# A change to a kernel

A Trainium2 kernel in Tile. Each change is traced through the code before it is run; then its result is given, and at the end why.

## The inputs

From the reference program:

~~~python
D_MODEL = 2048
BATCH = 1
SEQ = 1024
DEPTH = 1
ATTN_HEAD_DIM = 64
ATTN_WIDTH = D_MODEL // 2
ATTN_HEADS = ATTN_WIDTH // ATTN_HEAD_DIM
ATTN_KV_HEADS = ATTN_HEADS // 4
ATTN_GROUP = ATTN_HEADS // ATTN_KV_HEADS
ATTN_KV_COLS = ATTN_KV_HEADS * ATTN_HEAD_DIM
WINDOW = 128
BLOCK = 128
HALO = -(-WINDOW // BLOCK)
N_BUCKETS = 32
MAX_DISTANCE = 128
RET_WIDTH = D_MODEL - ATTN_WIDTH
RET_HEADS = 8
RET_VAL_DIM = RET_WIDTH // RET_HEADS
RET_KEY_DIM = RET_VAL_DIM // 2
RET_QK_COLS = RET_HEADS * RET_KEY_DIM
CHUNK = 128
ROPE_BASE = 10000.0
MIX_WIDTH = ATTN_WIDTH + RET_WIDTH
SPLIT_SIZES = (ATTN_WIDTH, ATTN_KV_COLS, ATTN_KV_COLS, ATTN_WIDTH,
               RET_QK_COLS, RET_QK_COLS, RET_WIDTH, RET_WIDTH)
IN_WIDTH = sum(SPLIT_SIZES)
EPS = 1e-6
kernel_name = 'hymba_swa_retention_block'
_drawn_inputs = setup_inputs
def setup_inputs(seed: int = 0) -> dict:
    key = jax.random.key(seed)
    ks = jax.random.split(key, 12)
    f32 = jnp.float32
    x = jax.random.normal(ks[0], (BATCH, SEQ, D_MODEL), f32)
    norm_w = 1.0 + 0.02 * jax.random.normal(ks[1], (DEPTH, D_MODEL), f32)
    w_in = jax.random.normal(ks[2], (DEPTH, D_MODEL, IN_WIDTH), f32) * D_MODEL ** -0.5
    attn_sink = 0.5 * jax.random.normal(ks[3], (DEPTH, ATTN_HEADS), f32)
    rel_bias = 0.1 * jax.random.normal(ks[4], (N_BUCKETS, ATTN_HEADS), f32)
    attn_out_norm_w = 1.0 + 0.02 * jax.random.normal(ks[5], (DEPTH, ATTN_WIDTH), f32)
    scales = jnp.log(2.0 ** (5.0 + jnp.arange(RET_HEADS, dtype=f32)) - 1.0)
    ret_decay_fwd = scales[None] + 0.05 * jax.random.normal(ks[6], (DEPTH, RET_HEADS), f32)
    ret_decay_bwd = scales[None] + 0.05 * jax.random.normal(ks[7], (DEPTH, RET_HEADS), f32)
    ret_gn_w = 1.0 + 0.02 * jax.random.normal(ks[8], (DEPTH, RET_WIDTH), f32)
    w_out = jax.random.normal(ks[9], (DEPTH, MIX_WIDTH, D_MODEL), f32) * MIX_WIDTH ** -0.5
    final_norm_w = 1.0 + 0.02 * jax.random.normal(ks[10], (D_MODEL,), f32)
    return {'x': x, 'norm_w': norm_w, 'w_in': w_in, 'attn_sink': attn_sink,
            'rel_bias': rel_bias, 'attn_out_norm_w': attn_out_norm_w,
            'ret_decay_fwd': ret_decay_fwd, 'ret_decay_bwd': ret_decay_bwd,
            'ret_gn_w': ret_gn_w, 'w_out': w_out, 'final_norm_w': final_norm_w}
def setup_inputs(seed=0):
    import zlib
    import numpy as np
    out = dict(_drawn_inputs(seed))
    spreads = {}
    factors = {'attn_sink': 8.0, 'attn_out_norm_w': 7.398, 'ret_gn_w': 8.0, 'final_norm_w': 2.863}
    for name, (base, spread) in spreads.items():
        noise = np.random.default_rng([zlib.crc32(name.encode()), seed]).standard_normal(out[name].shape)
        drawn = base * np.exp(spread * noise) if base else spread * noise
        out[name] = __import__('jax').numpy.asarray(drawn.astype(out[name].dtype))
    for name, factor in factors.items():
        out[name] = (out[name] * factor).astype(out[name].dtype)
    return out
~~~

## The kernel

This version passes the check below. Parts that the changes do not touch are left out, as marked.

~~~python
from collections import deque
from contextlib import ExitStack
import concourse.bass as bass
import concourse.tile as tile
from concourse import mybir
from concourse._compat import with_exitstack
from concourse.masks import make_identity
F32 = mybir.dt.float32
F32R = mybir.dt.float32r
AF = mybir.ActivationFunctionType
ALU = mybir.AluOpType
PSUM = bass.MemoryType.PSUM
DRAM = bass.MemoryType.DRAM
S, D, E = 1024, 2048, 5632
NK = D // 128
NT = S // 128
EPS = 1e-6
ATT, RET = 0, 1024
NT2 = 6
STD = [("ka", 0), ("va", 0), ("qa", 0), ("qa", 1), ("qa", 2), ("qa", 3)]
FAST = [("qk", 0), ("vr", 0), ("gr", 0), ("qk", 1), ("ga", 0), ("vr", 1), ("gr", 1), ("ga", 1)]
FAST += [("qk", 2), ("vr", 2), ("ga", 2), ("gr", 2), ("qk", 3), ("vr", 3), ("ga", 3), ("gr", 3)]
HALF = [[[0, 1, 2, 3], [8, 9, 10, 11]], [[4, 5, 6, 7], [12, 13, 14, 15]]]
PLACE = {kk: (half, y, j) for half in range(2) for y in range(2) for j, kk in enumerate(HALF[half][y])}
NO = 16
NS, NF = len(STD), len(FAST)
W_STD = 8 * NS
W_ALL = W_STD + 4 * NF
@with_exitstack
def hybrid_block(ctx: ExitStack, tc: tile.TileContext, a: dict, out: bass.AP):
    nc = tc.nc
    ctx.enter_context(tc.manual_schedule(engines={mybir.EngineType.Pool}))
    V, A, G, T, SP = nc.vector, nc.scalar, nc.gpsimd, nc.tensor, nc.sync
    dram = ctx.enter_context(tc.tile_pool(name="dram", bufs=1, space=DRAM))
    gd = dram.tile([2048, S], F32, name="gd")
    md = dram.tile([2048, S], F32, name="md")
    mpd = dram.tile([8, 128, 2, S], F32, name="mpd")
    kd = dram.tile([256, S], F32, name="kd")
    vd = dram.tile([4, 128, 8, 64], F32, name="vd")
    br = dram.tile([16, 512], F32, name="br")
    bd = dram.tile([16, 128, 512], F32, name="bd")
    dd = dram.tile([8, 128, 128], F32, name="dd")
    qdd = dram.tile([4, 128, 2, 128], F32, name="qdd")
    rbd = dram.tile([128, S], F32, name="rbd")
    qsd = dram.tile([8, 2, 128, S], F32, name="qsd")
    cd = dram.tile([28, 128, 512], F32, name="cd")
    xd = dram.tile([16, 128, 512], F32, name="xd")
    yd = dram.tile([NF, 4, 128, 512], F32, name="yd")
    xm = dram.tile([2, 2, 8, 128, 512], F32, name="xm")
    wc = dram.tile([4, 28, 128, 512], F32, name="wc")
    yo = dram.tile([8, 4, 128, 512], F32, name="yo")
    rqk = dram.tile([4, 2, 128, S], F32, name="rqk")
    vrd = dram.tile([4, 128, 8, 256], F32, name="vrd")
    cp = ctx.enter_context(tc.tile_pool(name="const", bufs=1))
    hp = ctx.enter_context(tc.tile_pool(name="h", bufs=1))
    wp = ctx.enter_context(tc.tile_pool(name="w", bufs=1))
    com = ctx.enter_context(tc.tile_pool(name="com", bufs=1))
    ps = ctx.enter_context(tc.tile_pool(name="ps", bufs=1, space=PSUM))
    ph_ctx = ctx.enter_context(ExitStack())
    stp = ph_ctx.enter_context(tc.tile_pool(name="start", bufs=1))
    cnt = [0]
    phase = [stp]
    def nm(p):
        cnt[0] += 1
        return f"{p}{cnt[0]}"
    rows = {}
    def new_row(r, dt=F32R):
        rows[r] = hp.tile([128, 1024], dt, tag=f"h{r}", name=nm(f"h{r}_"), bufs=1)
        return rows[r]
    ident = cp.tile([128, 128], F32, name="ident")
    nw = cp.tile([128, NK], F32, name="nw")
    ew = cp.tile([128, 16], F32, name="ew")
    nsink = cp.tile([128, 16], F32, name="nsink")
    sink = cp.tile([128, 16], F32, name="sink")
    kdec = cp.tile([128, 16], F32, name="kdec")
    cdec = cp.tile([128, 16], F32, name="cdec")
    rcol = cp.tile([128, 8], F32, name="rcol")
    mhalf = cp.tile([128, 8], F32, name="mhalf")
    ones = cp.tile([128, 2], F32, name="ones")
    pend, given, serial = deque(), {}, {}
    def out_of(pool, shape, dt, tag, bufs):
        n = given[tag] = given.get(tag, -1) + 1
        last = max((k for k, x in enumerate(pend) if x[2][0] == tag and x[2][1] <= n - bufs), default=-1)
        for _ in range(last + 1):
            pend.popleft()[1]()
        t = pool.tile(shape, dt, tag=tag, name=nm(tag + "_"), bufs=bufs)
        serial[t.name] = (tag, n)
        return t
    def store(dst, src, t, then=None, delay=7):
        def go():
            SP.dma_start(dst, src)
            if then is not None:
                then()
        pend.append((pt[0] + delay, go, serial[t.name]))
    def store_now(dst, src, then=None):
        A.dma_start(dst, src)
        if then is not None:
            then()
    def held(t, bufs):
        tag, n = serial[t.name]
        return t
    def flush(everything=False):
        while pend and (everything or pend[0][0] <= pt[0]):
            pend.popleft()[1]()
    def t2(dt=F32):
        return out_of(com, [128, 512], dt, "t2", NT2)
    def et_(tag):
        return out_of(com, [128, 512], F32, tag, 3 if tag == "e2" else 2)
    def rt(dt):
        return wp.tile([128, 512], dt, tag="r", name=nm("r"), bufs=8)
    def wpair(i):
        return w_high(), w_low()
    def w_high():
        return wp.tile([128, 512], F32R, tag="wh", name=nm("wh"), bufs=3)
    def w_low():
        return wp.tile([128, 512], F32R, tag="wl", name=nm("wl"), bufs=3)
    def small(k, tag, bufs=1):
        return phase[0].tile([128, k], F32, tag=tag, name=nm(tag), bufs=bufs)
    def psum(tag, bufs):
        return ps.tile([128, 512], F32, tag=tag, name=nm("ps" + tag), bufs=bufs)
    def pS():
        return psum("ST", 3)
    def pT():
        return psum("ST", 3)
    def pO():
        return psum("O", 1)
    def pM():
        return [psum("Ma", 2), psum("Ma", 2), psum("Mb", 2), psum("Mb", 2)]
    def tt(eng, o, x, y, op):
        eng.tensor_tensor(o, x, y, op)
    def stt(eng, o, x, s, y, op0, op1):
        eng.scalar_tensor_tensor(o, x, s, y, op0, op1)
    def split(o_hi, o_lo, x, eng=None):
        A.copy(o_hi, x)
        tt(eng or V, o_lo, x, o_hi.bitcast(F32), ALU.subtract)
    def rsqrt_small(v, k, tag, bufs=1):
        y = small(k, tag + "y", bufs)
        t = small(k, tag + "t", bufs)
        tt(G, y, v, mhalf[:, :k], ALU.pow)
        newton(t, v, y)
        return y, t
    def newton(t, v, y):
        tt(V, t, v, y, ALU.mult)
        tt(V, t, t, y, ALU.mult)
        V.tensor_scalar(t, t, -0.5, 1.5, ALU.mult, ALU.add)
    def col_to_rows(col, dst):
        for h in range(2):
            p = pS()
            for i in range(4):
# ... lines 150 to 157 left out
                )
            A.copy(dst[h], p)
    wraw, wsp = {}, {}
    n_w = [W_STD]
    def w_src(i):
        if i >= W_STD:
            return a["w_half"][i - W_STD]
        u, j = divmod(i, 8)
        return a["w_in"][8 * u + (j + 7) % 8 if u == NS - 1 else i]
    def w_load(i):
        if i < n_w[0] and i not in wraw and i not in wsp:
            if i < W_STD:
                r = et_("e11")
            else:
                r = rt(F32)
            SP.dma_start(r, w_src(i))
            wraw[i] = r
    def w_split(i):
        if i < n_w[0] and i not in wsp:
            hi, lo = wpair(i)
            split(hi, lo, wraw.pop(i), G)
            wsp[i] = (hi, lo)
    jobs, aux, post = deque(), deque(), deque()
    step = [0]
    done = set()
    def pump(queue, n):
        while queue and n > 0:
            g, wait = queue[0]
            if wait is not None:
# ... lines 187 to 214 left out
    def drain(queue, until):
        while until not in done:
            if not queue:
                flush(True)
                if until is None or until in done:
                    return
            g, _ = queue[0]
            try:
                queue[0] = (g, next(g))
            except StopIteration:
                queue.popleft()
    xraw, xrest = {}, {}
    def t4():
        return out_of(stp, [128, 1024], F32, "t4", 5)
    def x_load(k):
        if k < NK:
            xraw[k] = t4()
            if k:
                SP.dma_start(xraw[k], a["xT"][k])
            else:
                for z in range(2):
                    SP.dma_start(xraw[k][:, 512 * z : 512 * z + 512], a["xT"][k][:, 512 * z : 512 * z + 512])
    def hx(k, part, c0, c1):
        if k < 14:
            return rows[2 * k + part][:, c0:c1]
        z = c0 // 512
        return xrest[k, part, z][:, c0 - 512 * z : c1 - 512 * z]
    def x_split(k):
        if k < NK:
            r = xraw.pop(k)
            n = nw[:, k : k + 1]
            if k >= 14:
                for z in range(2):
                    for part in range(2):
                        xrest[k, part, z] = rt(F32R)
            for z in (0, 512) if k == 0 or k >= 14 else (0,):
                z1 = z + 512 if k == 0 or k >= 14 else 1024
                hi, lo, x = hx(k, 0, z, z1), hx(k, 1, z, z1), r[:, z:z1]
                if k:
                    A.activation(hi, x, AF.Copy, scale=n)
                else:
                    V.tensor_scalar(hi, x, n, None, ALU.mult)
                stt(V, lo, x, n, hi.bitcast(F32), ALU.mult, ALU.subtract)
    rb = []
    def setup():
        make_identity(nc, ident)
        SP.dma_start(ew, a["ew"])
        sb = a["attn_sink"]
        SP.dma_start(sink, bass.AP(tensor=sb.tensor, offset=sb.offset, ap=[[0, 128], [1, 16]]))
        G.memset(mhalf, -0.5)
        V.tensor_scalar(nsink, sink, -1.0, None, ALU.mult)
        yield
    def bias_rows():
        oh = t2()
        SP.dma_start(oh[0:33, :], a["onehot"])
        ra = small(16, "ra")
# ... lines 271 to 274 left out
        T.matmul(p[:16, :], ra[0:33, :], oh[0:33, :], start=True, stop=True)
        bt = t2()
        V.tensor_copy(bt[:16, :], p[:16, :])
        store(br, bt[:16, :], bt, lambda: done.add("rows"), 1)
        yield
    def bias_copies(g):
        yield ready("rows")
        for h in range(4 * g, 4 * g + 4):
            r = t2()
            b0 = br[h : h + 1, 0:512]
            SP.dma_start(r, bass.AP(tensor=b0.tensor, offset=b0.offset, ap=[[0, 128], [1, 512]]))
            yield
            yield
            store(bd[h], r, r, (lambda: done.add(("bias", g))) if h % 4 == 3 else None, 9)
            yield
    def sumsq():
        ssq = small(16, "ssq")
        tiles = {}
# ... lines 293 to 310 left out
        for _ in range(7):
            yield
        rb.extend(et_("e12") for _ in range(2))
        col_to_rows(rcol, rb)
        done.add("rb")
        apace[0] = 2.7
        yield
    def decay():
# ... lines 319 to 345 left out
        V.tensor_scalar(lg, dc, 0.0, None, ALU.min)
        tt(V, lg, lg, acc, ALU.subtract)
        yield
        A.activation(cdec, lg[:, :16], AF.Exp, scale=128.0)
# ... lines 350 to 357 left out
        for h in range(8):
            t = t2()
            o = t[:, 0:128]
            V.tensor_scalar(o, ab[:, 0:128], lg[:, h : h + 1], None, ALU.mult)
            stt(V, o, ab[:, 128:256], lg[:, 8 + h : 9 + h], o, ALU.mult, ALU.add)
            A.activation(o, o, AF.Exp)
            V.tensor_scalar(o, o, 0.125, None, ALU.mult)
            store(dd[h], o, t)
            if h % 2:
                yield
        for p in range(4):
            t = t2()
            o = t[:, 0:256]
            A.activation(o[:, 0:128], ab[:, 256:384], AF.Exp, scale=lg[:, 16 + p : 17 + p])
            A.activation(o[:, 128:256], ab[:, 384:512], AF.Exp, scale=lg[:, 20 + p : 21 + p])
            store(qdd[p], o.rearrange("p (d i) -> p d i", d=2), t, (lambda: done.add("decay")) if p == 3 else None)
            if p % 2:
                yield
    def combine():
        loaded = {}
        def load(j):
            loaded[j] = [t4() for _ in range(2)]
            for y in range(2):
                SP.dma_start(loaded[j][y], a["xT"][4 * y + j])
        load(0)
        yield
        load(1)
        yield
        for j in range(4):
            b = []
            for y in range(2):
                k = 4 * y + j
                for z in range(2):
                    b.append(loaded[j][y][:, 512 * z : 512 * z + 512])
                    stt(V, b[-1], b[-1], nw[:, k : k + 1], rb[z], ALU.mult, ALU.mult)
                yield
            b11, b12, b21, b22 = b
            for p, x, y in ((0, b11, 0), (6, b22, 1), (1, b21, 1)):
                store(cd[4 * p + j], x, loaded[j][y])
            def less(p, x, y):
                c = out_of(stp, [128, 512], F32, "crow", 8)
                tt(V, c, x, y, ALU.subtract)
                store(cd[4 * p + j], c, c)
                return c
            c1 = less(3, b12, b11)
            yield
            c2 = less(2, b22, c1)
            yield
            less(4, b22, b12)
            yield
            less(5, b21, c2)
            if j + 2 < 4:
                load(j + 2)
            yield
    def normalise_rest():
        loaded = {}
        for i in range(8 + 2):
            if i < 8:
                loaded[i] = t4()
                SP.dma_start(loaded[i], a["xT"][8 + i])
            yield
            if i >= 2:
                x = loaded.pop(i - 2)
                for z in range(2):
                    y = x[:, 512 * z : 512 * z + 512]
                    stt(V, y, y, nw[:, 6 + i : 7 + i], rb[z], ALU.mult, ALU.mult)
                    store(xd[2 * (i - 2) + z], y, x)
                yield
    def k_post(tiles):
        while "rb" not in done:
            yield
        for b, t in enumerate(tiles):
            et, hf = b // 2, b % 2
            stt(V, t, t, 0.125, rb[hf], ALU.mult, ALU.mult)
            store(kd[128 * et : 128 * et + 128, 512 * hf : 512 * hf + 512], t, t)
            yield
    def q_post(i, tiles):
        for b, t in enumerate(tiles):
            et, hf = b // 2, b % 2
            for part in range(2):
                x = t2(F32R)
                if part == 0:
                    A.copy(x, t)
                    hi = x
                else:
                    tt(V, x, t, hi.bitcast(F32), ALU.subtract)
                last = (lambda: done.add(("qa", i))) if b == 3 and part else None
                store(qsd[2 * i + et, part, :, 512 * hf : 512 * hf + 512], x.bitcast(F32), x, last, 10)
            yield
    acc = [None]
    def attn_job(g):
        att = phase[0]
        def k4(dt):
            return att.tile([128, 1024], dt, tag="k4", name=nm("k4_"), bufs=3)
        kh, kl, vs = k4(F32R), k4(F32R), k4(F32R)
        bias, qj, P, PT, st = {}, {}, {}, {}, {}
        def load_bias(h):
            bias[h] = att.tile([128, 384], F32, tag="bias", name=nm("bias"), bufs=3)
            b0 = bd[4 * g + h : 4 * g + h + 1, 0:1, 127:128]
            SP.dma_start(bias[h], bass.AP(tensor=b0.tensor, offset=b0.offset, ap=[[511, 128], [1, 384]]))
        def q_load(b2):
            pr, n = divmod(2 * b2, 8)
            q = att.tile([128, 2, 256], F32R, tag="qj", name=nm("qj"), bufs=2)
            for part in range(2):
                src = qsd[2 * g + pr, part, :, 128 * n : 128 * n + 256]
                SP.dma_start(q[64 * part : 64 * part + 64].bitcast(F32), src.rearrange("(c d) t -> d c t", c=2))
            qj[b2] = q
        load_bias(0)
        load_bias(1)
        q_load(0)
        for d2 in range(2):
            SP.dma_start(kl[64 * d2 : 64 * d2 + 64, :].bitcast(F32), kd[64 * g : 64 * g + 64, :])
        vs3 = vs.rearrange("p (t d) -> p t d", d=128)
        SP.dma_start(vs3[:, :, 64:128].bitcast(F32), vd[g])
        for _ in range(4):
            yield
        vr3 = vs3[:, :, 64:128].bitcast(F32)
        for hf in range(2):
            sl = slice(512 * hf, 512 * hf + 512)
            A.copy(kh[:, sl], kl[:, sl].bitcast(F32))
        A.copy(vs3[:, :, 0:64], vr3)
        yield
        for hf in range(2):
            sl = slice(512 * hf, 512 * hf + 512)
            tt(V, kl[:, sl], kl[:, sl].bitcast(F32), kh[:, sl].bitcast(F32), ALU.subtract)
        tt(V, vs3[:, :, 64:128], vr3, vs3[:, :, 0:64].bitcast(F32), ALU.subtract)
        def normalise(b):
            n = b % 8
            W = 128 * (min(n + 2, 8) - max(n - 1, 0))
            sums = st.pop(b)[1]
            V.reciprocal(sums, sums)
            x, y = P[2 * b], P[2 * b + 1]
            V.tensor_scalar(x[:, :W], x[:, :W], sums[:, 0:1], None, ALU.mult)
            A.activation(y[:, :W], y[:, :W], AF.Copy, scale=sums[:, 1:2])
        yield
        for t in range(32 + 8):
            if t >= 6 and t % 2 == 0 and (t - 6) // 2 < 16:
                b = (t - 6) // 2
                pr, n = divmod(b, 8)
                m0, m1 = max(n - 1, 0), min(n + 2, 8)
                hi, lo = PT.pop(b)
                o = pO()
                for i in range(m1 - m0):
                    T.matmul(o[:, :256], vs3[:, m0 + i, :], hi[:, i, :, :], start=(i == 0), stop=False)
                    T.matmul(o[:, :256], vs3[:, m0 + i, :], lo[:, i, :, :], start=False, stop=(i == m1 - m0 - 1))
                u = out_of(att, [128, 2, 128], F32, "u", 2)
                A.copy(u.rearrange("p h q -> p (h q)"), o[:, :256])
                last = (lambda: done.add(("attn", g))) if b == 15 else None
                store_now(mpd[2 * g + pr, :, :, 128 * n : 128 * n + 128], u, last)
            if t >= 4 and t - 4 < 32:
                j = t - 4
# ... lines 509 to 516 left out
                if c == 0:
                    PT[b] = tuple(
                        att.tile([128, 3, 2, 128], F32R, tag=w, name=nm(w), bufs=1) for w in ("PTh", "PTl")
                    )
                hi, lo = PT[b]
                p3 = p.rearrange("p (k q) -> p k q", q=128)[:, :nk, :]
                A.copy(hi[:, :nk, c, :], p3)
                tt(V, lo[:, :nk, c, :], p3, hi[:, :nk, c, :].bitcast(F32), ALU.subtract)
            if t < 32:
                b, c = divmod(t, 2)
# ... lines 527 to 537 left out
                x = att.tile([128, 388], F32, tag="P", name=nm("P"), bufs=4)
# ... lines 539 to 546 left out
                )
                if c == 0 and b:
                    normalise(b - 1)
                if t in (4, 16):
                    load_bias(2 if t == 4 else 3)
                if t % 4 == 1 and t + 3 < 32:
                    q_load(t // 4 + 1)
            if t == 32:
                normalise(15)
            yield
    def attn_sum(g):
        for _ in range(5):
            yield
        for kk in (2 * g, 2 * g + 1):
            for hf in range(2):
                sl = slice(512 * hf, 512 * hf + 512)
                x, y = t2(), t2()
                for part, z in ((0, x), (1, y)):
                    SP.dma_start(z, mpd[kk, 64 * part : 64 * part + 64, :, sl].rearrange("d h t -> (d h) t"))
                for _ in range(6):
                    yield
                tt(V, x, x, y, ALU.add)
                last = (lambda: done.add(("sum", g))) if kk % 2 and hf else None
                store(md[128 * kk : 128 * kk + 128, sl], x, x, last, 12)
                if kk:
                    A.activation(y, x, AF.Square)
# ... lines 573 to 576 left out
    def attn_norm():
# ... lines 578 to 587 left out
        for _ in range(5):
            yield
        rA = phase[0].tile([128, 1024], F32, tag="k4", name="rA", bufs=3)
        col_to_rows(y, [rA[:, 0:512], rA[:, 512:1024]])
        SP.dma_start(rbd, rA)
        done.add("attn_norm")
        yield
    def mixed(kk, hf):
        half, y, j = PLACE[kk]
        return xm[half, y, 4 * hf : 4 * hf + 4, :, 128 * j : 128 * j + 128].rearrange("b p t -> p b t")
    fetched = {}
    def ret_job(p):
        rp = phase[0]
        def r4(tag):
            return rp.tile([128, 1024], F32, tag=tag, name=nm(tag), bufs=1)
        def fetch(p, which):
# ... lines 604 to 606 left out
            if which == "rk":
# ... lines 608 to 610 left out
                t["dt"] = rp.tile([128, 2, 128], F32, tag="dt", name=nm("dt"))
                SP.dma_start(t["dt"], dd[2 * p : 2 * p + 2].rearrange("h j i -> j h i"))
                t["qd"] = rp.tile([128, 2, 128], F32, tag="qd", name=nm("qd"))
                SP.dma_start(t["qd"], qdd[p])
            else:
                t["vt"] = rp.tile([128, 8, 256], F32, tag="vt", name=nm("vt"))
# ... lines 617 to 623 left out
        def ahead(which):
            if p < 3 and ("qk", p + 1) in done and (which == "rk" or ("vr", p + 1) in done):
                fetch(p + 1, which)
        kT, SD, ST, QS, O = {}, {}, {}, {}, {}
        kcol = kdec.rearrange("p (d h) -> p h d", d=2)[:, 2 * p : 2 * p + 2, :]
        def k_tr(h):
            q = pT()
            for c in range(4):
                T.transpose(q[:, 128 * c : 128 * c + 128], rk[:, 512 * h + 128 * c : 512 * h + 128 * c + 128], ident)
            kT[h] = r4("kT")
            dst = kT[h].rearrange("p (c a d x) -> p c a d x", c=4, a=2, d=2)
            src = q.rearrange("p (c a x) -> p c a x", c=4, a=2)
            for ah in range(2):
                for d in range(2):
                    A.activation(dst[:, :, ah, d, :], src[:, :, ah, :], AF.Copy, scale=kcol[:, ah, d : d + 1])
        def s_t(ah, h):
# ... lines 640 to 646 left out
            sd = rp.tile([128, 4, 128], F32, tag="sd", name=nm("sd"), bufs=2)
            SD[ah, h] = sd
            return lambda: tt(
                V, sd, q.rearrange("p (c i) -> p c i", c=4), dt[:, ah : ah + 1, :].to_broadcast([128, 4, 128]), ALU.mult
            )
        def vsl(c8, ah):
            return vt[:, c8, 128 * ah : 128 * ah + 128]
        def kv(ah, h):
            q = pS()
            k4 = kT[h].rearrange("p (c a x) -> p c a x", c=4, a=2)
            for c in range(4):
                T.matmul(
                    q[:, 128 * c : 128 * c + 128], k4[:, c, ah, :], vsl(4 * h + c, ah),
                    start=(c == 0), stop=True, skip_group_check=True,
                )
            return lambda: scan(ah, h, q)
        def scan(ah, h, q):
            if h == 0:
# ... lines 665 to 683 left out
        def q_dec(ah, h):
            x = rp.tile([128, 512], F32, tag="qs", name=nm("qs"))
            src = rq[64 * ah : 64 * ah + 64, 512 * h : 512 * h + 512].rearrange("p (c i) -> p c i", c=4)
            for d in range(2):
                tt(G if d else V, x[64 * d : 64 * d + 64, :].rearrange("p (c i) -> p c i", c=4), src,
                   qd[64 * ah : 64 * ah + 64, d : d + 1, :].to_broadcast([64, 4, 128]), ALU.mult)
            QS[ah, h] = x
        def o_mm(ah, h, part):
            if part == 0:
                O[ah, h] = pO()
            o = O[ah, h]
            for c in (0, 1) if part == 0 else (2, 3):
                n = 4 * h + c
                T.matmul(o[:, 128 * c : 128 * c + 128], SD[ah, h][:, c, :], vsl(n, ah),
# ... lines 698 to 700 left out
            if part == 1:
                on = rp.tile([128, 4, 128], F32, tag="on", name=nm("on"), bufs=2)
                A.copy(on.rearrange("p c d -> p (c d)"), o)
                return lambda: spread(ah, h, on)
        def spread(ah, h, on):
            if True:
# ... lines 707 to 717 left out
        def o_fin(ah, h):
            on, mv2, v, y = O[ah, h]
            t = small(4, "bnt", 2)
            newton(t, v, y)
            tt(V, y, y, t, ALU.mult)
            stt(V, t, mv2[:, :, 0], -1.0, y, ALU.mult, ALU.mult)
            O[ah, h] = (on, t, y)
        def o_norm(ah, h):
            on, t, y = O[ah, h]
            for c in range(4):
                A.activation(on[:, c, :], on[:, c, :], AF.Identity, bias=t[:, c : c + 1], scale=y[:, c : c + 1])
            assert ("gr", p) in done
            e0 = RET + 128 * (2 * p + ah)
            so = t2()
            SP.dma_start(so, gd[e0 : e0 + 128, 512 * h : 512 * h + 512])
            O[ah, h] = (on, so)
        def o_tr(ah, h):
            on, so = O.pop((ah, h))
            q = pT()
            for c in range(4):
                T.transpose(q[:, 128 * c : 128 * c + 128], on[:, c, :], ident)
            e0 = RET + 128 * (2 * p + ah)
            last = (lambda: done.add(("ret", p))) if (ah, h) == (1, 1) else None
            def gated():
                kk = 8 + 2 * p + ah
                stt(V, so, so, ew[:, kk : kk + 1], q, ALU.mult, ALU.mult)
                store(mixed(8 + 2 * p + ah, h), so.rearrange("p (b t) -> p b t", b=4), so, last)
            return gated
        now = []
# ... lines 747 to 797 left out
    def spare(n):
        return rows[16 + n // 2][:, 512 * (n % 2) : 512 * (n % 2) + 512]
    def planned(plan):
        t0 = pt[0]
        for at, _, f, args in sorted(((x[0], n, x[1], x[2:]) for n, x in enumerate(plan)), key=lambda x: x[:2]):
            if pt[0] < t0 + at:
                yield lambda: pt[0] >= t0 + at
            f(*args)
        yield
    def attention_rows(i):
        for n in range(4):
            x = gated[i, n] = spare(16 + (4 * i + n) % 6)
            kk, hf = 2 * i + n // 2, n % 2
            SP.dma_start(x, md[128 * kk : 128 * kk + 128, 512 * hf : 512 * hf + 512])
    gated = {}
    def attention_gates(i, tiles):
        plan = []
        def silu(t):
            A.activation(t, t, AF.Silu)
        def keep(kk, hf, x):
            SP.dma_start(mixed(kk, hf), x.rearrange("p (b t) -> p b t", b=4))
            done.add(("mix", kk, hf))
        for n, t in enumerate(tiles):
            kk, hf, x = 2 * i + n // 2, n % 2, gated[i, n]
# ... lines 822 to 828 left out
    def w_row(st, y, z, j):
        return a["w_out"][((2 * st + y) * 2 + z) * 4 + j]
    def w_copies():
        plan = []
        for n in range(48):
            st, k = divmod(n, 12)
            p, j = (0, 1, 6)[k // 4], k % 4
            plan.append((8 * n, SP.dma_start, wc[st, 4 * p + j], w_row(st, p != 0, p == 6, j)))
        yield from planned(plan)
    def w_combine():
        plan = []
        def load(st, j, x, n):
            SP.dma_start(x[n], w_row(st, n // 2, n % 2, j))
        def less(x, n, m):
            tt(G, x[m], x[n], x[m], ALU.subtract)
        def less_to(x, n, m):
            tt(G, x[n], x[n], x[m], ALU.subtract)
        def keep(st, p, j, x):
            SP.dma_start(wc[st, 4 * p + j], x)
# ... lines 848 to 859 left out
        yield from planned(plan)
        done.add("wc")
    def evac(u, b, p, st):
        kind, i = STD[u]
        hf = b % 2
        d = t2()
        if kind == "va":
            for z in range(2):
# ... lines 868 to 873 left out
            for z in range(2):
                store(
                    vd[:, :, 2 * b + z, :].rearrange("g p d -> p g d"),
                    d[:, 256 * z : 256 * z + 256].rearrange("p (g d) -> p g d", g=4), d,
                )
        elif kind == "ka":
            (V.tensor_copy if b % 2 else A.copy)(d, p)
        else:
            tt(V, d, p, rb[hf], ALU.mult)
        st.append(d)
    todo, parts, rgap, rnext = deque(), deque(), [2.4], [0]
    def row_load(key, r, src):
        lo = new_row(r)[:, 512:1024].bitcast(F32)
        SP.dma_start(lo, src)
    def row_high(key, r, src):
        A.copy(rows[r][:, 0:512], rows[r][:, 512:1024].bitcast(F32))
    def row_low(key, r, src):
        hi, lo = rows[r][:, 0:512], rows[r][:, 512:1024]
        tt(V, lo, lo.bitcast(F32), hi.bitcast(F32), ALU.subtract)
        done.add(key)
    def rows_tick():
        if todo and pt[0] >= max(todo[0][0], rnext[0]):
            rnext[0] = max(rnext[0], pt[0] - 1) + rgap[0]
            x = todo.popleft()[1:]
            row_load(*x)
            parts.append((pt[0] + 10, row_high, *x))
        for n in range(2):
            if parts and pt[0] >= parts[0][0]:
                _, f, *x = parts.popleft()
                f(*x)
                if f is row_high:
                    parts.append((pt[0] + 2, row_low, *x))
                    at = sorted(parts, key=lambda y: y[0])
                    parts.clear()
                    parts.extend(at)
    def rows_done(keys):
        for key in keys:
            while key not in done:
                if todo:
                    todo[0] = (0, *todo[0][1:])
                rnext[0] = 0
                if parts:
                    parts[0] = (0, *parts[0][1:])
                rows_tick()
# ... lines 918 to 927 left out
    G.memset(ones, 1.0)
    A.copy(ones[:, 0:1], ones[:, 1:2])
    w_split(0)
    x_split(0)
# ... lines 932 to 940 left out
    def ready(*names):
        return lambda: all(n in done for n in names)
    def attention(g):
        if g == 1:
            pace[0] = 2.45
        yield ready(("qa", g), ("bias", g), "att")
        yield from attn_job(g)
    def after(gen, *names):
        yield ready(*names)
        assert all(n in done for n in names), names
        yield from gen
    for g in range(4):
# ... lines 953 to 956 left out
    def raw_room(q, which):
        if q < top[0]:
            for x in which:
                raws[q, x] = rt(F32)
    def raw_load(q, x):
        if q < NF:
            SP.dma_start(raws[q, x], a["w_fast"][q, x])
        elif q < top[0]:
            o = q - NF
            drain(jobs, ("ret", 1 if o < 8 else 3))
            assert all(("mix", kk, hf) in done for kk in (range(8) if o >= 8 else range(4)) for hf in range(2))
            SP.dma_start(raws[q, x], xm[o // 8, x % 2, 2 * (o % 4) + x // 2])
    def prep_sums(q, part):
        if not 0 <= q < top[0]:
            return
        eng = G
        if part == 0:
            sums[q] = rt(F32)
            tt(eng, raws[q, 0], raws[q, 0], raws[q, 2], ALU.subtract)
            tt(eng, sums[q], raws[q, 3], raws[q, 0], ALU.subtract)
        elif part == 1:
            tt(eng, raws[q, 2], raws[q, 2], raws[q, 3], ALU.add)
        else:
            tt(eng, sums[q], raws[q, 1], sums[q], ALU.subtract)
    def prep(q, p):
        src = {0: 0, 1: 1, 3: 2, 4: 0, 5: 3}.get(p)
        src = sums[q] if src is None else raws[q, src]
        hi, lo = wpair(q)
        split(hi, lo, src, G)
        ready_w[q, p] = (hi, lo)
    def place(q, p, j):
        return (4 * p if q < NF else (16, 20, 0, 4, 8, 24, 12)[p]) + j
    def multiply(q, p, between):
# ... lines 990 to 993 left out
        for j in range(4):
            ws = slice(128 * j, 128 * j + 128)
            r = place(q, p, j)
            hh, hl = rows[r][:, 0:512], rows[r][:, 512:1024]
            T.matmul(bank, wh[:, ws], hh, start=(j == 0 and p in (0, 1, 3)), stop=False, skip_group_check=True)
            T.matmul(bank, wh[:, ws], hl, start=False, stop=False, skip_group_check=True)
            T.matmul(bank, wl[:, ws], hh, start=False, stop=(j == 3), skip_group_check=True)
# ... lines 1001 to 1003 left out
    later, slot = deque(), [0]
    def lag(n, f):
        later.append((slot[0] + n, f))
    def run_later(everything=False):
        for _ in range(len(later)):
            at, f = later.popleft()
            if everything or at <= slot[0]:
                f()
            else:
                later.append((at, f))
    def quarter(b):
        return et_(("e11", "e12", "e2", "e2")[b])
    def partial(q, b):
        if (q, b) not in outs:
            outs[q, b] = quarter(b)
        return outs[q, b]
    def collect(q, p):
        ba, bb, bc = (banks.get((q, c)) for c in "abc")
        def take(b, bank):
            A.copy(partial(q, b), bank)
        def more(b, bank):
            tt(V, outs[q, b], bank, outs[q, b], ALU.add)
            deliver(q, b)
# ... lines 1027 to 1041 left out
    def deliver(q, b):
        t = outs.pop((q, b))
        if b == 2:
            store_now(yd[q, b], t)
        else:
            store(yd[q, b], t, t, None, 12)
    def slot_list(lo, hi):
        r = []
        for q in range(lo, hi + 1):
            for qq, p in ((q, 0), (q, 1), (q - 1, 6), (q, 2), (q - 1, 5), (q, 3), (q, 4)):
                if lo <= qq < hi:
                    r.append((qq, p))
        return r
    slots = slot_list(0, NF)
    LAST = NF - 1
    def gate_post(kind, i, tiles):
        yield
        yield
        for b, t in enumerate(tiles):
            et, hf = b // 2, b % 2
            A.activation(t, t, AF.Silu)
            c = (0 if kind == "ga" else 8) + 2 * i + et
            store_now(gd[128 * c : 128 * c + 128, 512 * hf : 512 * hf + 512], t)
            yield
            yield
        for _ in range(3 if i == 3 else 6):
            yield
        done.add((kind, i))
    def rope_post(i, tiles):
        for hf in range(2):
            sl = slice(512 * hf, 512 * hf + 512)
            cs, sn = t2(), t2()
            SP.dma_start(cs, a["cos"][:, sl])
            SP.dma_start(sn, a["sin"][:, sl])
            for _ in range(5):
                yield
            for et in range(2):
                t, sh = tiles[2 * et + hf], t2()
                V.stream_shuffle(sh, t, [z ^ 1 for z in range(32)])
                tt(G, t, t, cs, ALU.mult)
# ... lines 1082 to 1084 left out
                tt(V, t, t, sh, ALU.add)
                store(rqk[i, et, :, sl], t, t, (lambda: done.add(("qk", i))) if hf and et else None, 4)
                yield
    def value_post(i, tiles):
        yield
        yield
        for b, t in enumerate(tiles):
            et, hf = b // 2, b % 2
            p = pT()
            for c in range(4):
                T.transpose(p[:, 128 * c : 128 * c + 128], t[:, 128 * c : 128 * c + 128], ident)
            o = t2()
            A.copy(o, p)
            store_now(vrd[i, :, 4 * hf : 4 * hf + 4, 128 * et : 128 * et + 128], o.rearrange("p (c e) -> p c e", c=4))
            yield
            yield
        done.add(("vr", i))
    for u, (kind, i) in enumerate(STD):
        if u == 2:
            drain(aux, "rows")
        plain = [pS(), pS(), pT(), pO()] if u in (2, 4) else pM()
        st = []
        last_u = u == NS - 1
        for pos in range(NK):
# ... lines 1109 to 1117 left out
            if last_u and pos == 0:
# ... lines 1119 to 1121 left out
                phase[0] = ph_ctx.enter_context(tc.tile_pool(name="att", bufs=1, reuse_waits="tile"))
                acc[0] = phase[0].tile([128, 1024], F32, tag="acc", name="acc")
                done.add("att")
                for g in range(1, 4):
                    aux.append((bias_copies(g), None))
                for g in range(4):
                    aux.append((after(attn_sum(g), ("attn", g)), None))
                apace[0] = 3.0
            if last_u and pos == 0:
                for r in [*range(20), *range(24, 28), *range(20, 24)]:
                    todo.append((pt[0] + 4 * (r // 2 + 3) + 1, ("c", r), r, cd[r]))
            if last_u and pos == 7:
                raw_room(0, (2, 0, 3, 1))
                for x in (0, 2, 3, 1):
                    raw_load(0, x)
            elif last_u and pos == 13:
                prep_sums(0, 0)
                prep_sums(0, 1)
            elif last_u and pos in (12, 14):
                prep(*slots[pos // 2 - 6])
            wh, wl = wsp[wi]
            first, last = pos == 0, pos == NK - 1
            for b in range(4):
                p = plain[b]
                if kind == "va":
                    for z in range(2):
# ... lines 1148 to 1150 left out
                        po = p[:, 256 * z : 256 * z + 256]
                        T.matmul(po, hh, wh[:, ws], start=first and z == 0, stop=False, skip_group_check=True)
                        T.matmul(po, hh, wl[:, ws], start=False, stop=False, skip_group_check=True)
                        T.matmul(po, hl, wh[:, ws], start=False, stop=last, skip_group_check=True)
                else:
                    et, hf = b // 2, b % 2
                    ws = slice(256 * kk + 128 * et, 256 * kk + 128 * et + 128)
                    hh, hl = hx(k, 0, 512 * hf, 512 * hf + 512), hx(k, 1, 512 * hf, 512 * hf + 512)
                    T.matmul(p, wh[:, ws], hh, start=first, stop=False)
                    T.matmul(p, wh[:, ws], hl, start=False, stop=False)
                    T.matmul(p, wl[:, ws], hh, start=False, stop=last)
                if last:
                    if u >= 1:
                        drain(aux, "rb")
# ... lines 1165 to 1168 left out
        if kind == "ka":
            post.append((k_post(st), None))
        elif kind == "qa":
            post.append((q_post(i, st), None))
    def retention(p):
        yield ready(("qk", p), ("vr", p), "ret")
        if p == 3:
            pace[0] = 1.9
        yield from ret_job(p)
    def prepare(q, p, first):
        if p == 0 and q > first:
            prep_sums(q, 0)
        elif p == 6:
# ... lines 1182 to 1193 left out
        elif p == 3:
            raw_room(q + 1, (1,))
            raw_load(q + 1, 1)
    step[0] = 16 * NS
    side.append((w_copies(), None))
    for n, (q, p) in enumerate(slots):
        slot[0] = n
        prepare(q, p, 0)
        def between():
            if n + 2 < len(slots):
                prep(*slots[n + 2])
            run_later()
        if not q:
            rows_done([("c", r) for r in range(4 * p, 4 * p + 4)])
        multiply(q, p, between)
        collect(q, p)
        if q == LAST and p < 4:
            for r in range(4 * p, 4 * p + 4):
                todo.append((pt[0] + 2, ("x", r), r, xd[r]))
        if (q, p) == (LAST, 4):
            n_w[0] = W_ALL
            w_load(W_STD)
            w_load(W_STD + 1)
        elif (q, p) == (LAST, 6):
            w_split(W_STD)
    run_later(True)
    def o_rows(at, st, p):
        for j in range(4):
            todo.append((at, ("row", st, p, j), place(NF, p, j), wc[st, 4 * p + j]))
    oslots = slot_list(NF, NF + NO)
    dest, wanted, squares, outp, ys = {}, {}, {}, [None], {}
    for n, (q, p) in enumerate(oslots):
        b = {0: 0, 2: 1, 3: 3, 5: 2}.get(p)
        if b is not None:
            wanted.setdefault(max(n - 3, -1), []).append((q - NF, b))
    def open_output():
        drain(jobs, ("ret", 3))
        flush(True)
        ph_ctx.close()
        outp[0] = phase[0] = ph_ctx.enter_context(tc.tile_pool(name="outp", bufs=1, reuse_waits="tile"))
        ys["fw"] = phase[0].tile([128, D], F32, tag="fw", name="fw")
        s_ = a["final_norm_w"]
        SP.dma_start(ys["fw"], bass.AP(tensor=s_.tensor, offset=s_.offset, ap=[[0, 128], [1, D]]))
        ys["junk"] = pO()
        for blk in range(8):
            ys[blk] = phase[0].tile([128, 1024], F32, tag="y", name=nm("y"), bufs=8)
            squares[blk] = small(4, "sq", 8)
        apace[0] = 1.0
    def o_request(o, b):
        st, blk, f = o // 4, 2 * (o % 4) + b // 2, b % 2
        if st >= 2 and outp[0] is None:
            open_output()
        if st == 2:
            t = ys[blk][:, 512 * f : 512 * f + 512]
        else:
            t = t2() if st == 3 and b < 2 else quarter(b)
        dest[o, b] = t
        if st < 2:
            c0 = 1024 * st + 512 * f
            SP.dma_start(t, a["x"][128 * blk : 128 * blk + 128, c0 : c0 + 512])
        else:
            SP.dma_start(t, yo[4 * (st - 2) + o % 4, b])
    def o_collect(q, p):
        o = q - NF
        b, bank = {0: (0, "a"), 1: (0, "b"), 2: (1, "a"), 3: (3, "c"), 4: (3, "a"), 5: (2, "a"), 6: (1, "c")}[p]
        t = dest[o, b]
        tt(V, t, banks[q, bank], t, ALU.add)
        if p in (1, 4, 5, 6):
            o_deliver(o, b)
    def o_deliver(o, b):
        st, blk, f = o // 4, 2 * (o % 4) + b // 2, b % 2
        t = dest[o, b]
        if st < 2:
            store(yo[4 * st + o % 4, b], t, t, None, 6)
            return
        def square():
            z = 2 * (st - 2) + f
            A.activation(ys["junk"], t, AF.Square, accum_out=squares[blk][:, z : z + 1])
            if st == 3 and b in (1, 2):
                aux.append((finish(blk, (dest[o, b - b % 2], dest[o, b - b % 2 + 1])), None))
        lag(1, square)
    def finish(blk, ts):
        v, y, t = (small(1, x, 2) for x in ("fv", "fy", "ft"))
        V.tensor_reduce(v, squares[blk], mybir.AxisListType.X, ALU.add)
        V.tensor_scalar(v, v, 1.0 / D, EPS, ALU.mult, ALU.add)
        tt(G, y, v, mhalf[:, :1], ALU.pow)
        yield
        yield
        newton(t, v, y)
        tt(V, y, y, t, ALU.mult)
        for c in range(4):
            z = ys[blk][:, 512 * c : 512 * c + 512] if c < 2 else ts[c - 2]
            stt(V, z, z, y, ys["fw"][:, 512 * c : 512 * c + 512], ALU.mult, ALU.mult)
            yield
            dst = out[128 * blk : 128 * blk + 128, 512 * c : 512 * c + 512]
            if c < 2:
                SP.dma_start(dst, z)
            else:
                store(dst, z, z, None, 1)
            yield
    def o_ready(n):
        pass
    def first_slots(w, b):
        if (w, b) == (1, 0):
            top[0] = NF + NO
            raw_room(NF, (2, 0, 3, 1))
            for x in (0, 2, 3, 1):
                raw_load(NF, x)
        elif (w, b) == (3, 0):
            for x in wanted.pop(-1):
                o_request(*x)
# ... lines 1305 to 1310 left out
    for u, (kind, i) in enumerate(FAST):
        if u == 4:
# ... lines 1313 to 1317 left out
            phase[0] = ph_ctx.enter_context(tc.tile_pool(name="ret", bufs=1, reuse_waits="tile"))
            done.add("ret")
            pace[0], apace[0] = 3.0, 2.2
            for g in range(4):
# ... lines 1322 to 1337 left out
        tiles = []
        for w in range(4):
# ... lines 1340 to 1345 left out
            for b in range(4):
                et, hf = b // 2, b % 2
                p = whole[b]
                if kind == "ga" and (w, b) == (2, 0):
                    attention_rows(i)
                if w == 1 + b // 2:
                    tiles.append(quarter(b))
                    SP.dma_start(tiles[b], yd[u, b])
                for kk in range(2):
                    ws = slice(256 * kk + 128 * et, 256 * kk + 128 * et + 128)
                    row = 2 * (2 * w + kk) + hf
                    hh, hl = rows[row][:, 0:512], rows[row][:, 512:1024]
                    last = (w, kk) == (3, 1)
                    T.matmul(p, wh[:, ws], hh, start=(w, kk) == (0, 0), stop=False)
                    T.matmul(p, wh[:, ws], hl, start=False, stop=False)
                    T.matmul(p, wl[:, ws], hh, start=False, stop=last)
                    if last:
                        tt(V, tiles[b], p, tiles[b], ALU.add)
                    point()
# ... lines 1365 to 1377 left out
    for n, (q, p) in enumerate(oslots):
        slot[0] = n
        o = q - NF
        st = o // 4
# ... lines 1382 to 1384 left out
        def between():
            if n + 2 < len(oslots):
                o_ready(n + 2)
                prep(*oslots[n + 2])
            run_later()
        rows_done([("row", st, p, j) for j in range(4)])
        multiply(q, p, between)
        o_collect(q, p)
        if o % 4 == 3 and st < 3:
            rgap[0] = 2.0
            o_rows(pt[0] + 2, st + 1, p)
# ... lines 1396 to 1428 left out
def _layout(i):
# ... lines 1430 to 1432 left out
    wo = np.asarray(i["w_out"])[0]
    qa, ka, va, ga, qr, kr, vr, gr = 0, 1024, 1280, 1536, 2560, 3072, 3584, 4608
    def columns(kind, n):
        if kind == "qk":
            return np.concatenate([w[:, qr + 128 * n : qr + 128 * n + 128], w[:, kr + 128 * n : kr + 128 * n + 128]], axis=1)
        c0 = {"qa": qa, "ka": ka, "va": va, "ga": ga, "vr": vr, "gr": gr}[kind] + 256 * n
        c = w[:, c0 : c0 + 256]
        return c[:, paired(256)] if kind == "ga" else c
    def paired(n):
        return np.arange(n).reshape(-1, 2, 64).transpose(0, 2, 1).reshape(-1)
# ... lines 1443 to 1471 left out
def kernel(**inputs):
# ... lines 1473 to 1477 left out
    for name, v in _layout(inputs).items():
        v = np.ascontiguousarray(v)
        arrays["in_" + name] = v
        args[name] = nc.dram_tensor("in_" + name, v.shape, mybir.dt.from_np(v.dtype), kind="ExternalInput").ap()
    out = nc.dram_tensor("out_0", (S, D), F32, kind="ExternalOutput").ap()
# ... lines 1483 to 1487 left out
~~~

## The check

Each version is built for the chip and then run in the instruction-level simulator with its race detector on. The run must end, and the outputs must be finite and agree with the reference within bounds. A version can fail by a data race, a semaphore race, a deadlock, NaN or inf, wrong values, a read of memory that it has not written, or a refusal by the build. The simulator fills memory that was never written with NaN and refuses most reads of bytes that still belong to an earlier tile. Tile gives a tile its slot at its first write; tiles of one tag take their slots in the order in which the code first writes them, while other ready work may be reordered; a deadlock over slots is found when the kernel is built.

## Change 1, to the kernel above

~~~diff
--- before.py
+++ after.py
@@ -29,7 +29,7 @@
 @with_exitstack
 def hybrid_block(ctx: ExitStack, tc: tile.TileContext, a: dict, out: bass.AP):
     nc = tc.nc
-    ctx.enter_context(tc.manual_schedule(engines={mybir.EngineType.Pool}))
+    ctx.enter_context(tc.manual_schedule(engines={mybir.EngineType.Pool,mybir.EngineType.Activation,mybir.EngineType.DVE,mybir.EngineType.SP,mybir.EngineType.PE}))
     V, A, G, T, SP = nc.vector, nc.scalar, nc.gpsimd, nc.tensor, nc.sync
     dram = ctx.enter_context(tc.tile_pool(name="dram", bufs=1, space=DRAM))
     gd = dram.tile([2048, S], F32, name="gd")
@@ -434,16 +434,16 @@
     def q_post(i, tiles):
         for b, t in enumerate(tiles):
             et, hf = b // 2, b % 2
-            for part in range(2):
-                x = t2(F32R)
-                if part == 0:
-                    A.copy(x, t)
-                    hi = x
-                else:
-                    tt(V, x, t, hi.bitcast(F32), ALU.subtract)
-                last = (lambda: done.add(("qa", i))) if b == 3 and part else None
-                store(qsd[2 * i + et, part, :, 512 * hf : 512 * hf + 512], x.bitcast(F32), x, last, 10)
-            yield
+            hi = t2(F32R)
+            A.copy(hi, t)
+            store(qsd[2 * i + et, 0, :, 512 * hf : 512 * hf + 512], hi.bitcast(F32), hi, None, 10)
+            for _ in range(3):
+                yield
+            tt(V, t.bitcast(F32R), t, hi.bitcast(F32), ALU.subtract)
+            last = (lambda: done.add(("qa", i))) if b == 3 else None
+            store(qsd[2 * i + et, 1, :, 512 * hf : 512 * hf + 512], t, t, last, 10)
+            for _ in range(3):
+                yield
     acc = [None]
     def attn_job(g):
         att = phase[0]
@@ -1246,7 +1246,7 @@
         if st == 2:
             t = ys[blk][:, 512 * f : 512 * f + 512]
         else:
-            t = t2() if st == 3 and b < 2 else quarter(b)
+            t = t2() if o == NO - 1 or st == 3 and b < 2 else quarter(b)
         dest[o, b] = t
         if st < 2:
             c0 = 1024 * st + 512 * f
~~~

### Trace

1. The hunks, in order.
 - Hunk 1 puts Pool, Activation, DVE, SP and PE under `manual_schedule`; before, only Pool was there. It touches every tag and the order of the other four queues, but no shape or value.
 - Hunk 2 rewrites `q_post`. Per quarter `b`, `hi` comes from `t2`, is copied by ScalarE and is stored; three yields follow. VectorE then writes the low part over `t`, `t` is stored, and three more yields follow. It touches tag `t2` (6 slots) and DRAM `qsd`.
 - Hunk 3 gives all four quarters of `o == NO - 1` (15) a `t2` tile. Before, b = 2 and 3 came from `quarter(b)`, tag `e2` with 3 slots.

2. Hunk 2, names and operands. `t` is the `d = t2()` of `evac`, so `serial[t.name]` exists for `store(..., t, t, last, 10)`. `hi` is assigned before it is read, and `A.copy(hi, t)` writes the whole [128, 512] tile. The subtraction has two SBUF inputs starting at partition 0, hence in one quadrant. Its output covers exactly its first input, element for element. The Trainium skill warns that a partial overlap is spoilt by the two-port mode, but `tensor_tensor` has no such mode and this overlap is exact. Legal.

3. Hunk 2, values. Part 0 of `qsd[2 * i + et, 0, ...]` is the rounded high part, and part 1 is `t - hi` written through `t.bitcast(F32R)`. The old code wrote the same difference to an F32R tile. `q_load` copies parts 0 and 1 to partitions 0..63 and 64..127 as before. Does anything else still want the old `t`? `st` goes to `q_post` alone on the printed lines, and the high copy is emitted before the overwrite, so Tile holds the overwrite until that read is over. The values agree.

4. Hunk 2, completion flag. `last` rides on the store of `t` for b = 3. `pend` is a FIFO: `flush` and `out_of` both pop from the left, so the high store of b = 3 is issued before the low one. When `("qa", i)` is added, all eight DMAs have been traced, and `q_load` comes later in trace order, with Tile's dependency on `qsd`. Closed.

5. What hunk 1 can break. Tile still inserts all semaphores, so races are not the natural result. The danger is a first write that waits for a slot whose last reader stands later on the same queue, or on a queue stuck behind it. Formerly VectorE, ScalarE, PE and SP could take other ready work first.

6. The old `q_post` shows why hunk 2 is there. Four `d` tiles are numbers 0..3, and b = 0 takes 4 and 5. For b = 1, `hi` is 6 and the low tile 7. At 7, tiles 1, 2, 3 and 6 are live, and 4 and 5 may still be in `pend`. The new form allocates one tile per quarter: 4, 5, 6, 7. At number 6, `out_of` pops every store up to that of tile 0. The store of tile 4 stands before it in `pend` and is out by then. At 7, tile 1's store is popped likewise. At most four `t` tiles and one `hi` are in work, which leaves one slot of six.

7. Can other `t2` users close that last slot? During the last unit `bias_copies` loads one tile per three yields of `aux`. With d = 0..3, hi = 4, r = 5, hi = 6, r = 7: at 6 the stores of 4 and 0 are out, so tiles 1, 2, 3, 5 and 6 are live and 7 has a slot. With hi = 7 after t1 is finished and r = 8, tiles 2, 3, 5 and 7 can be live, with the popped ones gone. It fits.

8. `decay` takes two `t2` tiles per yield. If it fell between `hi` and the subtraction of b = 0, tiles 0..4 plus one decay tile would fill six slots, and its second tile would wait for a delayed SP store. Whether it runs at that time depends on `pump`, on `point` and on the order of `aux`, all left out. Likewise 24 yields must fit before the next `evac` takes four tiles. The pt counts (`4 * (r // 2 + 3) + 1` for rows used one unit later) suggest about 64 points in a unit, which leaves room if `post` advances per point. Not closed by printed lines; it stays a risk.

9. SP order with tag `t4`. `combine` loads numbers 2j+4 and 2j+5 with five slots. For 2j+5, `out_of` pops stores up to number 2j, so the store that frees the slot is ahead of the load on SP. `normalise_rest` loads i after the tile i-5 has been normalised and its stores popped. Both hold in strict order.

10. Attention in strict order.
 - `P` has 4 slots: P[t-4] is transposed in the earlier block of step t, before `x` is allocated.
 - `PTh`/`PTl` have one slot: PT.pop(b) and its matmuls at t = 2b+6 stand before the allocation for b+1 in that step.
 - `qj` has 2 slots: the load of q 2 is at t = 5, and q 0 is last used at t = 3.
 - `bias` has 3 slots: the fourth load is at t = 16, and head 0 is last used at t = 14. The last loads, at t = 29, are excluded by `t + 3 < 32`.
 - `pO()` has one bank and is emptied by `A.copy` straight after its matmuls.

11. PSUM in units 2 and 4. `plain` holds all three ST banks and the O bank for the whole unit. `drain(aux, "rows")` precedes unit 2, and `drain(aux, "rb")` runs at the end of unit 1, so the printed users `bias_rows` and `col_to_rows(rcol, rb)` are past. Attention needs "att", set in unit 5. No printed ST user remains inside those units.

12. Hunk 3. The tail of the slot list is (15,0), (15,1), (14,6), (15,2), (14,5), (15,3), (15,4), (15,6), (15,5), positions 0..8. Requests come three slots ahead: 15 b3 at position 2 and 15 b2 at position 5. With `e2` the order is 13b3, 13b2, 14b3, 14b2, 15b3, 15b2, so 15b2 would want 14b3's or 14b2's slot at position 5. But 14 b2 is delivered only at position 4, and its `finish` is queued after the lagged square. That would block in strict order. With `t2` the order is 13b0, 13b1, 14b0, 14b1, 15b0, 15b1, 15b3, 15b2.

13. The new `t2` requests. 15b3 needs 13b0 and 15b2 needs 13b1. Their `finish` was queued after (13,6), at position -5, seven and ten slots before. It has about ten yields at `apace` 1.0, and pending stores are popped by `out_of`. For o = 14, b2 is asked for at position 1 and 13b3's finish was queued near position -2, so `e2` keeps its spacing there. Later, `store(dst, z, z, None, 1)` finds the new tiles in `serial`. Closed.

14. Weighing. No race, wrong value or illegal operand follows from the printed lines. The only live fault is a slot deadlock under strict order. The places where the old code would have met it are the ones hunks 2 and 3 relieve, and `out_of` issues freeing stores ahead of new tiles. The riskiest new access is the delayed in-place write of `t` in `q_post`; the prefix pop in `out_of` and the single `t2` per quarter carry it. The forecast is a pass, with a deadlock as the alternative.

Verdict before the run: it passes the check (chance of passing: 68 in 100).

### Result

The version passed the check.

## Why change 1 passed

A near version deadlocked:

~~~text
DeadlockException: Deadlock detected!
Tile e2_2869_14737 (needed by I-14738, InstDMACopy from kernel.py::1255) is waiting for a slot of tag 'e2' of pool 'com' (bufs=3); all of that tag's slots are held by e2_2827_14483, e2_2855_14644, e2_2859_14666.
If the tiles on a line above must be live at the same time, raise bufs= for their tag or give some of them another tag.
  line 1483, in kernel: with tile.TileContext(nc) as tc:
~~~

From that version to this one:

~~~diff
--- before.py
+++ after.py
@@ -1247,5 +1247,5 @@
             t = ys[blk][:, 512 * f : 512 * f + 512]
         else:
-            t = t2() if st == 3 and b < 2 else quarter(b)
+            t = t2() if o == NO - 1 or st == 3 and b < 2 else quarter(b)
         dest[o, b] = t
         if st < 2:
~~~

Strict order on SP makes the last output rows the tightest place. In slot-list order tag `e2` serves 14b3, 14b2, 15b3, 15b2 (output row, quarter). With three slots, 15b2 would need 14b3's or 14b2's slot. `wanted.setdefault(max(n - 3, -1), [])` asks for 15b2 three slots before (15,5). 14b2 is collected at (14,5), only one slot before that request. Its `finish`, which stores both 14b3 and 14b2, is queued only after `lag(1, square)`. `out_of` cannot help, because those stores are not yet in `pend`. The load of 15b2 therefore goes ahead of them on SP and waits for a slot that they free.

The near version stopped there: an `InstDMACopy` at `SP.dma_start(t, yo[...])` needed an `e2` tile while three held all slots. They are likely 14b3, 14b2 and 15b3: the name counters' gaps of 28, 4 and 10 suit requests 6, 1 and 3 slots apart. `o == NO - 1` moves 15b3 and 15b2 to `t2`, where six slots let them follow 13b0 and 13b1, whose `finish` was queued much earlier. The rule, that a slot request may not precede on its in-order queue the store that frees the slot, comes from the code and the message.

The trace in hindsight. Step 12 decided it: it predicted the near version's block, with the right tag and tile, and step 13 the spacing that avoids it.

Step 6 is false at "leaves one slot of six": when tile 5 is taken, the stores of 0 and 4 may still be pending, so 0 to 5 hold all six. `out_of` at number 6 then pops the store of 0, so its conclusion stands.

Steps 7 and 8 guess at the pace of `pump` and `point`; step 12 rests on unseen lines for where requests are served, and steps 10 and 11 on left-out bias and PSUM users. The pass settles step 8's `decay` and `evac` doubt for this schedule in the build. Chip behaviour: not run.

To carry over. When a change fixes the order of all engine queues, list each tag's tiles in request order and check that the store freeing the needed slot is emitted before the load that takes it on the same queue, especially for the last tiles of a pipelined loop.
